# A change to a kernel

A Trainium2 kernel in Tile for eight cores. Each change is traced through the code before it is run; then its result is given, and at the end why.

## The inputs

From the reference program:

~~~python
D_MODEL = 1024
BATCH = 1
SEQ = 1024
DEPTH = 1
D_MIX = 2 * D_MODEL
D_SSM = D_MIX // 2
SSM_HEAD_DIM = 64
SSM_HEADS = D_SSM // SSM_HEAD_DIM
SSM_GROUPS = 2
SSM_HEADS_PER_GROUP = SSM_HEADS // SSM_GROUPS
D_STATE = 128
D_CONV = 5
CHUNK = 128
D_XBC = D_SSM + 2 * SSM_GROUPS * D_STATE
D_ATTN = D_MIX - D_SSM
ATTN_HEADS = 8
ATTN_HEAD_DIM = D_ATTN // ATTN_HEADS // 2
ATTN_V_DIM = 2 * ATTN_HEAD_DIM
Q_BLOCK = 128
D_IN_PROJ = D_SSM + D_XBC + 2 * SSM_HEADS + 4 * D_ATTN
ALPHA = (2.0 * DEPTH) ** 0.25
BETA = (8.0 * DEPTH) ** -0.25
LN_EPS = 1e-5
RMS_EPS = 1e-5
kernel_name = "hybrid_ssd_diffattn_deepnorm_encoder"
_first_inputs = setup_float32
_narrow_inputs = setup_float32
~~~

The reference program's inputs, by name, type and shape, before any split over the cores:

~~~text
x: bfloat16 [1, 1024, 1024]
ln_emb_g: bfloat16 [1024]
ln_emb_b: bfloat16 [1024]
w_in: bfloat16 [1, 1024, 6688]
conv_w: bfloat16 [1, 5, 1536]
conv_b: bfloat16 [1, 1536]
A_log_fwd: bfloat16 [1, 16]
A_log_bwd: bfloat16 [1, 16]
dt_bias_fwd: bfloat16 [1, 16]
dt_bias_bwd: bfloat16 [1, 16]
D_skip: bfloat16 [1, 16]
ssm_norm_g: bfloat16 [1, 1024]
lambda_q1: bfloat16 [1, 64]
lambda_k1: bfloat16 [1, 64]
lambda_q2: bfloat16 [1, 64]
lambda_k2: bfloat16 [1, 64]
subln_g: bfloat16 [1, 128]
w_out: bfloat16 [1, 2048, 1024]
ln_g: bfloat16 [1, 1024]
ln_b: bfloat16 [1, 1024]
~~~

## The kernel

This version passes the check below.

~~~python
import numpy as np
import ml_dtypes
import concourse.bass as bass
from concourse import mybir
AF = mybir.ActivationFunctionType
ALU = mybir.AluOpType
AX = mybir.AxisListType
BF = mybir.dt.bfloat16
F32 = mybir.dt.float32
ALLC = ("core_a", "core_b", "hbm")
GROUPS = [list(range(8))]
ALPHA = 2.0 ** 0.25
EPS = 1e-5
LAM_INIT = 0.8 - 0.6
GUARD = 3600.0
def input_shard_spec():
    return {
        "x": (None, ALLC, None),
        "A_log_fwd": (None, ALLC),
        "A_log_bwd": (None, ALLC),
        "dt_bias_fwd": (None, ALLC),
        "dt_bias_bwd": (None, ALLC),
        "D_skip": (None, ALLC),
    }
def _const_tables():
    pos = np.arange(1024)
    blk, off = pos // 128, pos % 128
    qrow = np.zeros((64, 1024), np.float32)
    for i in range(8):
        ind = (blk == i).astype(np.float32)
        qrow[i] = ind
        qrow[8 + i] = ind
        qrow[16 + i] = ind * off
    krow = np.zeros((8, 64, 1024), np.float32)
    dtile = np.zeros((8, 128, 128), np.float32)
    ar = np.arange(128)
    for h in range(8):
        slope = 2.0 ** -(h + 1)
        for i in range(8):
            s = np.sign(i - blk).astype(np.float32)
            krow[h, i] = -slope * s * 128 * (i - blk)
            krow[h, 8 + i] = slope * s * off
            krow[h, 16 + i] = -slope * s
        krow[h, 32:40] = 1.0
        dtile[h] = -slope * np.abs(ar[:, None] - ar[None, :])
    up = (ar[:, None] <= ar[None, :]).astype(np.float32)
    lo = (ar[:, None] >= ar[None, :]).astype(np.float32)
    misc = np.concatenate([np.eye(128, dtype=np.float32), up, lo, ((ar[:, None] % 32) == np.arange(8)[None, :]).astype(np.float32)], axis=1)
    b = ml_dtypes.bfloat16
    return qrow.astype(b), krow.astype(b), dtile.astype(b), misc.astype(b), np.concatenate([np.eye(128, dtype=np.float32), up, lo, np.ones((128, 128), np.float32)], axis=1)
def kernel(tc, ins, outs):
    nc = tc.nc
    out = outs[0]
    qrow_n, krow_n, dtile_n, misc_n, miscf_n = _const_tables()
    qrow_d = nc.inline_tensor(qrow_n, name="c_qrow")
    krow_d = nc.inline_tensor(krow_n, name="c_krow")
    dtile_d = nc.inline_tensor(dtile_n, name="c_dtile")
    misc_d = nc.inline_tensor(misc_n, name="c_misc")
    miscf_d = nc.inline_tensor(miscf_n, name="c_miscf")
    scr = nc.dram_tensor("scr_rows", [32, 128], F32)
    x, w_in, w_out = ins["x"], ins["w_in"], ins["w_out"]
    pid = nc.sync.partition_id()
    grp = pid // 4
    vpid = nc.vector.partition_id()
    import contextlib
    with contextlib.ExitStack() as st:
        pool = st.enter_context(tc.sbuf_pool(name="sb", bufs=1))
        wk = st.enter_context(tc.sbuf_pool(name="wk", bufs=2))
        pa = st.enter_context(tc.psum_pool(name="pa", bufs=2))
        pb = st.enter_context(tc.psum_pool(name="pb", bufs=4))
        st.enter_context(nc.allow_non_contiguous_dma(reason="column slices"))
        st.enter_context(nc.allow_low_precision(reason="bf16 kernel"))
        SHARE = {"res": "xt", "xt": "xt", "E": "g8b", "sq2": "pT0", "us": "g2", "R0": "ga4", "R1": "ga5","R2":"ga6","R3":"ga7", "fin": "hT", "hw": "g4a", "H0": "g4a", "H1": "wxs", "wbc": "g4b", "wqk": "g4c", "xe": "g4b", "usq": "g4c",
                 "bca": "g8", "rows": "g8", "dg": "g4d", "cbm": "g4d", "wtm": "g6", "yt": "g6", "xp": "g2", "u": "g2", "uT": "hTr0", "xsT": "g2c", "yT": "g2c"}
        def T(name, shape, dt=BF):
            return pool.tile(shape, dt, name=name, tag=SHARE.get(name, name))
        def PA(dt=F32):
            return pa.tile([128, 1024], dt, name="psa", tag="A")
        def PB(shape, dt=F32):
            return pb.tile(shape, dt, name="psb", tag="B")
        ms = tc.manual_schedule()
        st.enter_context(ms)
        xt = T("xt", [128, 1024])
        nc.sync.dma_start(out=xt[:], in_=x[0, :, :])
        smr = T("smr", [64, 128])
        nc.scalar.dma_start(out=smr[0:8, :], in_=ins["ln_emb_g"][:].rearrange("(k p) -> k p", p=128))
        nc.scalar.dma_start(out=smr[8:16, :], in_=ins["ln_emb_b"][:].rearrange("(k p) -> k p", p=128))
        cmisc = T("cmisc", [128, 392])
        nc.scalar.dma_start(out=cmisc[:], in_=misc_d[:, :])
        ident, upm, lom = cmisc[:, 0:128], cmisc[:, 128:256], cmisc[:, 256:384]
        bmask = cmisc[:, 384:392]
        smc = T("smc", [32, 128])
        def wslice(col, n=128):
            return w_in[0, :, bass.ds(col, n)].rearrange("(k p) c -> p k c", p=128)
        wxs = T("wxs", [128, 8, 128])
        nc.sync.dma_start(out=wxs[:], in_=wslice(1024 + 128 * pid))
        wbc = T("wbc", [128, 8, 256])
        nc.sync.dma_start(out=wbc[:, :, 0:128], in_=wslice(2048 + 128 * grp))
        nc.sync.dma_start(out=wbc[:, :, 128:256], in_=wslice(2304 + 128 * grp))
        for j, col in enumerate((128 * pid, 1024 + 128 * grp, 1280 + 128 * grp)):
            nc.sync.dma_start(out=smc[5 * j:5 * j + 5, :], in_=ins["conv_w"][0, :, bass.ds(col, 128)])
            nc.sync.dma_start(out=smc[15 + j:16 + j, :], in_=ins["conv_b"][0:1, bass.ds(col, 128)])
        neghalf = T("neghalf", [128, 8], F32)
        nc.gpsimd.memset(neghalf[:], -0.5)
        hT = T("hT", [128, 10, 8, 128])
        nc.gpsimd.memset(hT[:, 0], 0.0)
        nc.gpsimd.memset(hT[:, 9], 0.0)
        va = T("va", [128, 8, 130])
        nc.gpsimd.memset(va[:, :, 128:130], 1.0)
        oq = T("oq", [128, 4])
        nc.gpsimd.memset(oq[:], 0.0)
        nc.gpsimd.memset(oq[:, 0:1], 1.0)
        nc.gpsimd.memset(oq[:, 3:4], 1.0)
        mx32 = T("mx32", [32, 32], F32)
        nc.gpsimd.memset(mx32[:], 0.0)
        xp = T("xp", [128, 1028])
        nc.gpsimd.memset(xp[:, 0:2], 0.0)
        nc.gpsimd.memset(xp[:, 1026:1028], 0.0)
        def rsqrt(dst, src, n, scale):
            tmp = wk.tile([128, n], F32, name="rs_t%d" % n)
            nc.vector.tensor_scalar(tmp[:], src, scale, EPS, op0=ALU.mult, op1=ALU.add)
            nc.gpsimd.tensor_tensor(dst, tmp[:], neghalf[:, 0:n], op=ALU.pow)
        st1 = T("st1", [128, 2, 6], F32)
        mv1 = T("mv1", [128, 2], F32)
        rs1 = T("rs1", [128, 1], F32)
        for i in range(2):
            nc.vector.bn_stats(st1[:, i, :], xt[:, i * 512:(i + 1) * 512])
        nc.vector.bn_aggr(mv1[:], st1[:].rearrange("p a b -> p (a b)"))
        rsqrt(rs1[:], mv1[:, 1:2], 1, 1.0)
        pwm = PA()
        for i in range(10):
            nc.tensor.matmul(pwm[:, 0:512], lhsT=hT[:, 0, 0, :], rhs=hT[:, 0, 0:4, :], start=True, stop=True)
        pgb = PB([128, 64], BF)
        nc.tensor.transpose(pgb[:, 0:16], smr[0:16, :], ident[0:16, 0:16])
        gb = T("gb", [128, 16], F32)
        nc.vector.tensor_copy(gb[:], pgb[:, 0:16])
        xn = T("xn", [128, 1024])
        hTr = [T("hTr%d" % q, [128, 4, 128]) for q in range(2)]
        ptx = [PB([128, 512], BF) for q in range(2)]
        for s in range(2):
            nc.vector.tensor_scalar(xn[:, s * 512:(s + 1) * 512], xt[:, s * 512:(s + 1) * 512], mv1[:, 0:1], rs1[:], op0=ALU.subtract, op1=ALU.mult)
            for k in range(4):
                nc.tensor.transpose(ptx[s][:, k * 128:(k + 1) * 128], xn[:, (4 * s + k) * 128:(4 * s + k + 1) * 128], ident)
        for k in range(4):
            nc.vector.tensor_scalar(hTr[0][:, k, :], ptx[0][:, k * 128:(k + 1) * 128], gb[:, k:k + 1], gb[:, 8 + k:9 + k], op0=ALU.mult, op1=ALU.add)
            nc.scalar.activation(hTr[1][:, k, :], ptx[1][:, k * 128:(k + 1) * 128], AF.Identity, bias=gb[:, 12 + k:13 + k], scale=gb[:, 4 + k:5 + k])
        NCH = 4
        ch = [hT[:, 1:9, 2 * s:2 * s + 2, :].rearrange("p r k t -> p r (k t)") for s in range(NCH)]
        with tc.collective(replica_groups=GROUPS, shared_outs=list(ch), sems=NCH) as cc:
            for s in range(NCH):
                n = cc.remote_dma_broadcast_einops(ch[s], hTr[s // 2][:, 2 * (s % 2):2 * (s % 2) + 2, :].rearrange("p k t -> p (k t)"), remote_sem=cc.sems[s], repeat="R p f -> S p R f")
                cc.wait_inc(cc.sems[s], n, acquire=[ch[s]])
        psm = PB([128, 64], BF)
        nc.tensor.transpose(psm[:, 0:18], smc[0:18, :], ident[0:18, 0:18])
        cwc = T("cwc", [128, 18], F32)
        nc.vector.tensor_copy(cwc[:], psm[:, 0:18])
        wqk = T("wqk", [128, 8, 256])
        wtm = T("wtm", [128, 8, 384])
        wdt = T("wdt", [128, 8, 32])
        nc.gpsimd.tensor_copy(wdt[0:1, 0, 0:1], hT[0:1, 1, 0, 0:1])
        dg = T("dg", [128, 3, 5, 128])
        for j in (0, 1, 2):
            for k in range(5):
                nc.gpsimd.tensor_scalar(dg[:, j, k, :], ident, cwc[:, 5 * j + k:5 * j + k + 1], 1.0, op0=ALU.mult, op1=ALU.mult)
        nc.sync.dma_start(out=wdt[:], in_=w_in[0, :, 2560:2592].rearrange("(k p) c -> p k c", p=128))
        par = T("par", [128, 10])
        for j, n in enumerate(("A_log_fwd", "A_log_bwd", "dt_bias_fwd", "dt_bias_bwd", "D_skip")):
            nc.sync.dma_start(out=par[:, 2 * j:2 * j + 2], in_=ins[n][0:1, :].to_broadcast([128, 2]))
        nc.sync.dma_start(out=wqk[:, :, 0:128], in_=wslice(2592 + 128 * pid))
        cmf = T("cmf", [128, 512], F32)
        nc.sync.dma_start(out=cmf[:], in_=miscf_d[:, :])
        identf, upf, lof, onesf = (cmf[:, i * 128:(i + 1) * 128] for i in range(4))
        nc.sync.dma_start(out=wqk[:, :, 128:256], in_=wslice(3616 + 128 * pid))
        nc.sync.dma_start(out=wtm[:, :, 0:128], in_=wslice(5664 + 128 * pid))
        nc.sync.dma_start(out=wtm[:, :, 128:256], in_=wslice(0 + 128 * pid))
        nc.sync.dma_start(out=wtm[:, :, 256:384], in_=wslice(4640 + 128 * pid))
        qa = [T("qa0", [128, 1024]), T("qa1", [128, 1024])]
        ka = [T("ka0", [128, 1024]), T("ka1", [128, 1024])]
        def hrhs(k, half):
            return hT[:, 1 + 4 * half:5 + 4 * half, k, :]
        psx = PA()
        for s in range(4):
            for half in range(2):
                for k in range(2 * s, 2 * s + 2):
                    nc.tensor.matmul(psx[:, half * 512:(half + 1) * 512], lhsT=wxs[:, k, :], rhs=hrhs(k, half), start=(k == 0), stop=(k == 7))
        w4 = vpid % 4
        hw = T("hw", [128, 8, 260])
        for s in range(2):
            ks = slice(4 * s, 4 * s + 4)
            for a in range(2):
                nc.vector.tensor_copy(hw[:, ks, 2 + a * 128:130 + a * 128], hT[:, bass.ds(2 * w4 + 1 + a, 1), ks, :].rearrange("p r k t -> p (r k) t"))
            nc.vector.tensor_copy(hw[:, ks, 0:2], hT[:, bass.ds(2 * w4, 1), ks, 126:128].rearrange("p r k t -> p (r k) t"))
            nc.vector.tensor_copy(hw[:, ks, 258:260], hT[:, bass.ds(2 * w4 + 3, 1), ks, 0:2].rearrange("p r k t -> p (r k) t"))
        nc.scalar.copy(xp[:, 2:514], psx[:, 0:512])
        nc.scalar.copy(xp[:, 514:1026], psx[:, 512:1024])
        wd4 = T("wd4", [128, 8, 4])
        nc.vector.tensor_copy(wd4[:].rearrange("p k (d h) -> p k d h", d=2),
                              wdt[:].rearrange("p k (d h) -> p k d h", d=2)[:, :, :, bass.ds(2 * vpid, 2)])
        psd = PB([128, 512])
        psdv = psd[:, 0:32].rearrange("p (t j) -> p t j", j=4)
        for t in range(8):
            for k in range(8):
                nc.tensor.matmul(psdv[:, t, :], lhsT=hT[:, 1 + t, k, :], rhs=wd4[:, k, :], start=(k == 0), stop=(k == 7))
        nc.scalar.preload_act_table_set("natural_log_exp_and_others")
        dtx = T("dtx", [128, 4, 8], F32)
        nc.vector.tensor_tensor(dtx[:], psd[:, 0:32].rearrange("p (t j) -> p j t", j=4), par[:, 4:8].unsqueeze(2).to_broadcast([128, 4, 8]), op=ALU.add)
        dta_ = T("dtabs", [128, 32], F32)
        dtxf = dtx[:].rearrange("p a b -> p (a b)")
        nc.vector.scalar_tensor_tensor(dta_[:], in0=dtxf, scalar=-1.0, in1=dtxf, op0=ALU.mult, op1=ALU.max)
        aneg = T("aneg", [128, 4], F32)
        nc.scalar.activation(aneg[:], par[:, 0:4], AF.Exp)
        nc.vector.tensor_scalar(aneg[:], aneg[:], -1.0, None, op0=ALU.mult)
        bcp = T("bcp", [128, 2, 260])
        for j in range(2):
            ps = PB([128, 260])
            for k in range(8):
                nc.tensor.matmul(ps[:], lhsT=wbc[:, k, j * 128:(j + 1) * 128], rhs=hw[:, k, :], start=(k == 0), stop=(k == 7))
            nc.vector.tensor_copy(bcp[:, j, :], ps[:])
        bco = T("bco", [128, 2, 256])
        bca = T("bca", [128, 8, 512])
        bcT = T("bcT", [128, 4, 2, 256])
        vgrp = vpid // 4
        def BT(c):
            return bcT[:, c // 2, 0, (c % 2) * 128:(c % 2) * 128 + 128]
        def CT(c):
            return bcT[:, c // 2, 1, (c % 2) * 128:(c % 2) * 128 + 128]
        xtm = T("xtm", [128, 8, 128])
        btm = T("btm", [128, 8, 128])
        cbm = T("cbm", [128, 2, 8, 128])
        xsT = T("xsT", [128, 1024])
        def bconv(j):
            ps = PB([128, 256])
            for k in range(5):
                nc.tensor.matmul(ps[:], lhsT=dg[:, 1 + j, k, :], rhs=bcp[:, j, k:k + 256], start=(k == 0), stop=(k == 4))
            nc.scalar.activation(bco[:, j, :], ps[:], AF.Silu, bias=cwc[:, 16 + j:17 + j])
        psxc = PA()
        def xconv_mm(half):
            for k in range(5):
                nc.tensor.matmul(psxc[:, half * 512:(half + 1) * 512], lhsT=dg[:, 0, k, :], rhs=xp[:, k + half * 512:k + half * 512 + 512], start=(k == 0), stop=(k == 4))
        def xconv_act():
            nc.scalar.activation(xsT[:], psxc[:], AF.Silu, bias=cwc[:, 15:16])
        def proj_half(ps, j, half, k0=0, k1=8):
            for k in range(k0, k1):
                nc.tensor.matmul(ps[:, half * 512:(half + 1) * 512], lhsT=wqk[:, k, j * 128:(j + 1) * 128], rhs=hrhs(k, half), start=(k == 0), stop=(k == 7))
        nc.scalar.activation(dta_[:], dta_[:], AF.Exp, scale=-1.0)
        nc.scalar.activation(dta_[:], dta_[:], AF.Ln, bias=1.0)
        dt = T("dt", [128, 4, 8], F32)
        dtf = dt[:].rearrange("p a b -> p (a b)")
        nc.vector.scalar_tensor_tensor(dtf, in0=dtxf, scalar=0.0, in1=dta_[:], op0=ALU.max, op1=ALU.add)
        dtA = T("dtA", [128, 4, 8], F32)
        nc.vector.tensor_tensor(dtA[:], dt[:], aneg[:].unsqueeze(2).to_broadcast([128, 4, 8]), op=ALU.mult)
        dtAf = dtA[:].rearrange("p a b -> p (a b)")
        lnd = T("lnd", [128, 32], F32)
        nc.vector.tensor_scalar(lnd[:], dtf, 1e-30, None, op0=ALU.max)
        nc.scalar.activation(lnd[:], lnd[:], AF.Ln)
        xconv_mm(0)
        ps = PB([128, 64])
        nc.tensor.matmul(ps[:, 0:16], lhsT=upf, rhs=dtAf[:, 0:16], start=True, stop=True)
        nc.tensor.matmul(ps[:, 16:32], lhsT=lof, rhs=dtAf[:, 16:32], start=True, stop=True)
        nc.tensor.matmul(ps[:, 32:64], lhsT=onesf, rhs=dtAf, start=True, stop=True)
        cs = T("cs", [128, 64], F32)
        nc.vector.tensor_copy(cs[:], ps[:])
        xconv_mm(1)
        csT = PB([32, 128])
        nc.tensor.transpose(csT[:], cs[:, 0:32], identf)
        csr = T("csr", [32, 128], F32)
        nc.vector.tensor_copy(csr[:], csT[:])
        nc.sync.dma_start(out=scr[:, :], in_=csr[:])
        al = T("al", [128, 32], F32)
        nc.vector.tensor_tensor(al[:], cs[:, 0:32], lnd[:], op=ALU.subtract)
        tmp32 = T("tmp32", [128, 32], F32)
        nc.vector.tensor_tensor(tmp32[:], cs[:, 32:64], al[:], op=ALU.subtract)
        ee = T("ee", [128, 96], F32)
        nc.scalar.activation(ee[:, 64:96], tmp32[:], AF.Exp)
        nc.scalar.activation(ee[:, 0:64], cs[:], AF.Exp)
        ee3 = ee[:].rearrange("p (a c) -> p a c", c=8)
        nc.scalar.preload_act_table_set("silu_and_others")
        bconv(0)
        bconv(1)
        with tc.collective(replica_groups=GROUPS, shared_outs=[bca[:]], sems=1) as cc:
            (r,) = cc.sems
            n = cc.remote_dma_broadcast_einops(bca[:], bco[:].rearrange("p a b -> p (a b)"), remote_sem=r, repeat="R p f -> S p R f")
            cc.wait_inc(r, n, acquire=[bca[:]])
        xconv_act()
        nc.scalar.preload_act_table_set("exp_and_others")
        R = [T("R%d" % j, [128, 8, 128], F32) for j in range(4)]
        scf = scr[:, :].rearrange("a b -> (a b)").unsqueeze(0)
        for j in range(4):
            nc.sync.dma_start(out=R[j][:].rearrange("p a b -> p (a b)"), in_=scf[:, j * 1024:(j + 1) * 1024].to_broadcast([128, 1024]))
        nc.sync.dma_start(out=qa[0][64:128, :], in_=qrow_d[:, :])
        nc.sync.dma_start(out=qa[1][0:64, :], in_=qrow_d[:, :])
        kr = krow_d[bass.ds(pid, 1), :, :].rearrange("a p c -> (a p) c")
        nc.sync.dma_start(out=ka[0][64:128, :], in_=kr)
        nc.sync.dma_start(out=ka[1][0:64, :], in_=kr)
        dtile = T("dtile", [128, 128])
        nc.sync.dma_start(out=dtile[:], in_=dtile_d[bass.ds(pid, 1), :, :].rearrange("a p c -> (a p) c"))
        lqk = T("lqk", [128, 4, 64])
        for j, n in enumerate(("lambda_q1", "lambda_k1", "lambda_q2", "lambda_k2")):
            nc.sync.dma_start(out=lqk[:, j, :], in_=ins[n][0:1, :].to_broadcast([128, 64]))
        smg = T("smg", [16, 128])
        nc.sync.dma_start(out=smg[0:8, :], in_=ins["ssm_norm_g"][0, :].rearrange("(k p) -> k p", p=128))
        nc.sync.dma_start(out=smg[8:9, :], in_=ins["subln_g"][0:1, :])
        rows = T("rows", [128, 4, 1024])
        for j, n in enumerate(("ln_emb_g", "ln_emb_b")):
            nc.sync.dma_start(out=rows[:, j, :], in_=ins[n][:].unsqueeze(0).to_broadcast([128, 1024]))
        for j, n in enumerate(("ln_g", "ln_b")):
            nc.sync.dma_start(out=rows[:, 2 + j, :], in_=ins[n][0:1, :].to_broadcast([128, 1024]))
        wo = T("wo", [128, 16, 1024])
        for j in range(4):
            nc.sync.dma_start(out=wo[:, 4 * j:4 * j + 4, :], in_=w_out[0, 512 * j:512 * (j + 1), :].rearrange("(k p) c -> p k c", p=128))
        def EX(j4):
            for j in range(8):
                jj = 8 * j4 + j
                nc.vector.tensor_scalar(R[j4][:, j, :], R[j4][:, j, :], al[:, jj:jj + 1], lnd[:, jj:jj + 1], op0=ALU.subtract, op1=ALU.min)
        E = T("E", [128, 32, 128])
        def EE(j4):
            nc.scalar.activation(E[:, 8 * j4:8 * j4 + 8, :], R[j4][:], AF.Exp)
        EX(0)
        psq = PA()
        proj_half(psq, 0, 0)
        proj_half(psq, 0, 1)
        ps = PB([128, 1024], BF)
        for c in range(8):
            nc.tensor.transpose(ps[:, c * 128:(c + 1) * 128], xsT[:, c * 128:(c + 1) * 128], ident)
        nc.vector.tensor_copy(xtm[:].rearrange("p c f -> p (c f)"), ps[:])
        xe = T("xe", [128, 8, 2, 128])
        x4 = xtm[:].rearrange("p c (h q) -> p c h q", h=2)
        for d in range(2):
            for h in range(2):
                s2 = ee3[:, 8 + 2 * d + h, :].unsqueeze(2).to_broadcast([128, 8, 64])
                nc.gpsimd.tensor_tensor(xe[:, :, d, h * 64:(h + 1) * 64], x4[:, :, h, :], s2, op=ALU.mult)
        xD = T("xD", [128, 8, 128])
        for h in range(2):
            nc.gpsimd.tensor_tensor(xD[:, :, h * 64:(h + 1) * 64], x4[:, :, h, :], par[:, 8 + h:9 + h].unsqueeze(2).to_broadcast([128, 8, 64]), op=ALU.mult)
        sq2 = T("sq2", [128, 2, 1024])
        sqq, sqk = sq2[:, 0, :], sq2[:, 1, :]
        nc.scalar.mul(qa[0][0:64, :], psq[0:64, :], 0.125)
        nc.scalar.mul(qa[1][64:128, :], psq[64:128, :], 0.125)
        nc.scalar.activation(sqq, psq[:], AF.Square, scale=0.125)
        nc.vector.tensor_copy(bcT[:].rearrange("p w a t -> p w (a t)"), bca[:, bass.ds(4 * vgrp, 4), :])
        EX(1)
        psk = PA()
        proj_half(psk, 1, 0)
        proj_half(psk, 1, 1)
        nc.scalar.activation(sqk, psk[:], AF.Square)
        nc.scalar.copy(ka[1][64:128, :], psk[64:128, :])
        nc.scalar.copy(ka[0][0:64, :], psk[0:64, :])
        def EM(j4):
            nc.vector.tensor_tensor(E[:, 8 * j4:8 * j4 + 8, :], E[:, 8 * j4:8 * j4 + 8, :], cbm[:, j4 // 2], op=ALU.mult)
        H = [T("H%d" % d, [128, 8, 128]) for d in range(2)]
        nc.gpsimd.memset(H[0][:, 0, :], 0.0)
        nc.gpsimd.memset(H[1][:, 7, :], 0.0)
        stps = [T("ss%d" % q, [128, 2, 256]) for q in range(4)]
        def ST(q):
            ps = PB([128, 2, 256])
            for c in range(2):
                nc.tensor.matmul(ps[:, c, :], lhsT=btm[:, 2 * q + c, :], rhs=xe[:, 2 * q + c, :, :].rearrange("p d f -> p (d f)"), start=True, stop=True)
            nc.scalar.copy(stps[q][:], ps[:])
        def HREC(k, d):
            src = (k - 1) if d == 0 else (8 - k)
            dst = k if d == 0 else (7 - k)
            eng = nc.vector
            for h in range(2):
                eng.scalar_tensor_tensor(
                    H[d][:, dst, h * 64:(h + 1) * 64], in0=H[d][:, src, h * 64:(h + 1) * 64],
                    scalar=ee3[:, 4 + 2 * d + h, src:src + 1],
                    in1=stps[src // 2][:, src % 2, d * 128 + h * 64:d * 128 + (h + 1) * 64], op0=ALU.mult, op1=ALU.add)
        gz = T("gz", [128, 8, 256])
        nlam = T("nlam", [128, 1], F32)
        fl = T("fl", [1, 1], mybir.dt.int32)
        mt = T("mt", [32, 32], F32)
        pst_ = {}
        zh_ = [T("zh%d" % i, [128, 256]) for i in range(2)]
        def TM(t):
            ps = PB([128, 384])
            for k in range(8):
                nc.tensor.matmul(ps[:], lhsT=hT[:, 1 + t, k, :], rhs=wtm[:, k, :], start=(k == 0), stop=(k == 7))
            pst_[t] = ps
        def TME(t):
            ps = pst_[t]
            nc.scalar.activation(gz[:, t, :], ps[:, 0:256], AF.Tanh, scale=0.5)
            zh = zh_[t % 2]
            nc.scalar.mul(zh[:], ps[:, 0:256], 0.5)
            nc.gpsimd.tensor_tensor(gz[:, t, :], gz[:, t, :], zh[:], op=ALU.mult)
            nc.gpsimd.tensor_tensor(gz[:, t, :], gz[:, t, :], zh[:], op=ALU.add)
            nc.vector.tensor_copy(va[:, t, 0:128], ps[:, 256:384])
        EE(0)
        TM(0)
        EX(2)
        TME(0)
        EE(1)
        TM(1)
        TME(1)
        psn = PA()
        for half in range(2):
            hs = slice(half * 512, (half + 1) * 512)
            nc.tensor.matmul(psn[0:2, hs], lhsT=oq[:, 0:2], rhs=sqq[:, hs], start=True, stop=False)
            nc.tensor.matmul(psn[0:2, hs], lhsT=oq[:, 2:4], rhs=sqk[:, hs], start=False, stop=True)
        ps = PB([128, 1024], BF)
        for c in range(8):
            nc.tensor.transpose(ps[:, c * 128:(c + 1) * 128], BT(c), ident)
        nc.vector.tensor_copy(btm[:].rearrange("p c f -> p (c f)"), ps[:])
        TM(2)
        TME(2)
        nc.vector.tensor_reduce(mx32[0:2, 0:1], psn[0:2, :], axis=AX.X, op=ALU.max)
        nc.vector.transpose(mt[:], mx32[:])
        nc.vector.tensor_scalar(fl[:], mt[0:1, 0:1], mt[0:1, 1:2], GUARD, op0=ALU.mult, op1=ALU.is_gt)
        ST(0)
        ST(3)
        TM(3)
        TME(3)
        HREC(1, 0)
        HREC(1, 1)
        ST(1)
        ST(2)
        for q in range(2):
            ps = PB([128, 4, 128])
            for c in range(4):
                nc.tensor.matmul(ps[:, c, :], lhsT=BT(4 * q + c), rhs=CT(4 * q + c), start=True, stop=True)
            for d, m in enumerate((upm, lom)):
                nc.vector.tensor_tensor(cbm[:, d, 4 * q:4 * q + 4, :], ps[:], m.unsqueeze(1).to_broadcast([128, 4, 128]), op=ALU.mult)
        TM(4)
        TME(4)
        HREC(2, 0)
        HREC(2, 1)
        HREC(3, 0)
        HREC(3, 1)
        EX(3)
        EE(2)
        TM(5)
        TME(5)
        HREC(4, 0)
        HREC(4, 1)
        TM(6)
        TME(6)
        EE(3)
        HREC(5, 0)
        HREC(5, 1)
        TM(7)
        TME(7)
        rv = nc.values_load(fl[0:1, 0:1], engines=[mybir.EngineType.PE, mybir.EngineType.DVE], min_val=0, max_val=1, skip_runtime_bounds_check_because="flag is 0 or 1")
        mxc = T("mxc", [128, 128], F32)
        mrow = T("mrow", [128, 128])
        with tc.If(rv > 0):
            nc.vector.memset(mxc[:], 0.0)
            for r_, base in ((0, 96), (1, 32)):
                for i in range(8):
                    ps = PA()
                    for half in range(2):
                        nc.tensor.matmul(ps[:, half * 512:(half + 1) * 512], lhsT=qa[r_][:, i * 128:(i + 1) * 128], rhs=ka[r_][:, half * 512:(half + 1) * 512], start=True, stop=True)
                    nc.tensor.matmul(ps[:, i * 128:(i + 1) * 128], lhsT=ident, rhs=dtile[:], start=False, stop=True, skip_group_check=True)
                    nc.vector.tensor_reduce(mxc[:, base + i:base + i + 1], ps[:], axis=AX.X, op=ALU.max)
            ps = PB([128, 128])
            nc.tensor.transpose(ps[:], mxc[:], identf)
            nc.vector.tensor_scalar(mrow[:], ps[:], -1.0, None, op0=ALU.mult)
            for r_, base in ((0, 96), (1, 32)):
                nc.vector.tensor_tensor(qa[r_][base:base + 8, :].rearrange("p (b t) -> p b t", b=8),
                                        mrow[base:base + 8, :].unsqueeze(1).to_broadcast([8, 8, 128]),
                                        bmask[base:base + 8, :].unsqueeze(2).to_broadcast([8, 8, 128]), op=ALU.mult)
        pT = [T("pT%d" % h_, [128, 8, 2, 512]) for h_ in range(2)]
        def S(half, J):
            ps = PA()
            for r_ in range(2):
                o_ = ps[:, r_ * 512:(r_ + 1) * 512]
                nc.tensor.matmul(o_, lhsT=ka[r_][:, J * 128:(J + 1) * 128], rhs=qa[r_][:, half * 512:(half + 1) * 512], start=True, stop=True)
                if J // 4 == half:
                    jj = J % 4
                    nc.tensor.matmul(ps[:, r_ * 512 + jj * 128:r_ * 512 + (jj + 1) * 128], lhsT=ident, rhs=dtile[:], start=False, stop=True, skip_group_check=True)
            nc.scalar.activation(pT[half][:, J, :, :].rearrange("p a b -> p (a b)"), ps[:], AF.Exp)
        o_all = T("o_all", [128, 8, 128])
        ssq = T("ssq", [128, 8], F32)
        rs_o = T("rs_o", [128, 8], F32)
        ya = T("ya", [128, 8, 128])
        av_ = {}
        def AVM(i, r_):
            half, ii = i // 4, i % 4
            if r_ == 0:
                av_[i] = PB([128, 2, 256])
            ps = av_[i]
            for J in range(8):
                nc.tensor.matmul(ps[:, r_, 0:129], lhsT=pT[half][:, J, r_, ii * 128:(ii + 1) * 128], rhs=va[:, J, 0:129], start=(J == 0), stop=(J == 7))
        def AV(i):
            AVM(i, 0)
            AVM(i, 1)
            AVE(i)
        def AVE(i):
            ps = av_[i]
            rr = wk.tile([128, 2], F32, name="rr")
            nc.vector.reciprocal(rr[:], ps[:, :, 128])
            t1 = wk.tile([128, 128], F32, name="t1")
            if True:
                nc.vector.tensor_scalar(t1[:], ps[:, 1, 0:128], rr[:, 1:2], nlam[:], op0=ALU.mult, op1=ALU.mult)
            nc.vector.scalar_tensor_tensor(o_all[:, i, :], in0=ps[:, 0, 0:128], scalar=rr[:, 0:1], in1=t1[:], op0=ALU.mult, op1=ALU.add)
            sq = wk.tile([128, 128], BF, name="sq")
            nc.scalar.activation(sq[:], o_all[:, i, :], AF.Square, accum_out=ssq[:, i:i + 1])
        epsc = T("epsc", [128, 1], F32)
        nc.gpsimd.memset(epsc[:], EPS)
        def arsqrt(dst, src, scale):
            nc.scalar.activation(dst, src, AF.Ln, bias=epsc[:], scale=scale)
            nc.scalar.activation(dst, dst, AF.Exp, scale=-0.5)
        def YA(i0, i1):
            arsqrt(rs_o[:, i0:i1], ssq[:, i0:i1], 1.0 / 128)
            for i in range(i0, i1):
                nc.vector.scalar_tensor_tensor(ya[:, i, :], in0=o_all[:, i, :], scalar=rs_o[:, i:i + 1], in1=gz[:, i, 0:128], op0=ALU.mult, op1=ALU.mult)
        yt = T("yt", [128, 8, 2, 128])
        def YOFF(q):
            ps = PB([128, 2, 4, 64])
            for c in range(2):
                cc_ = 2 * q + c
                for d in range(2):
                    nc.tensor.matmul(ps[:, c, 2 * d:2 * d + 2, :].rearrange("p a b -> p (a b)"), lhsT=CT(cc_), rhs=H[d][:, cc_, :], start=True, stop=True)
            for c in range(2):
                cc_ = 2 * q + c
                nc.vector.tensor_tensor(yt[:, cc_, :, :].rearrange("p d (h f) -> p (d h) f", h=2), ps[:, c, :, :],
                                        ee3[:, 0:4, cc_].unsqueeze(2).to_broadcast([128, 4, 64]), op=ALU.mult)
        u = T("u", [128, 8, 128])
        def YD(q):
            ps = PB([128, 4, 128])
            sl = slice(4 * q, 4 * q + 4)
            nc.tensor.matmul(ps[:].rearrange("p c f -> p (c f)"), lhsT=ident, rhs=xD[:, sl, :].rearrange("p c f -> p (c f)"), start=True, stop=False, skip_group_check=True)
            for c in range(4):
                cc_ = 4 * q + c
                for d in range(2):
                    for h in range(2):
                        nc.tensor.matmul(ps[:, c, h * 64:(h + 1) * 64], lhsT=E[:, (2 * d + h) * 8 + cc_, :], rhs=xtm[:, cc_, h * 64:(h + 1) * 64], start=False, stop=False, skip_group_check=True)
            for d in range(2):
                nc.tensor.matmul(ps[:], lhsT=ident, rhs=yt[:, sl, d, :], start=False, stop=(d == 1), skip_group_check=True)
            nc.vector.tensor_tensor(u[:, sl, :], ps[:], gz[:, sl, 128:256], op=ALU.mult)
        hres = T("hres", [128, 1024], F32)
        nc.gpsimd.tensor_tensor(hres[:], xn[:], rows[:, 0, :], op=ALU.mult)
        nc.gpsimd.tensor_tensor(hres[:], hres[:], rows[:, 1, :], op=ALU.add)
        nc.gpsimd.tensor_scalar(hres[:], hres[:], ALPHA, 1.0, op0=ALU.mult, op1=ALU.mult)
        for k in range(6, 8):
            HREC(k, 0)
            HREC(k, 1)
        EM(0)
        S(0, 0)
        S(0, 1)
        YOFF(0)
        EM(1)
        S(0, 2)
        YOFF(1)
        EM(2)
        S(0, 3)
        YOFF(2)
        EM(3)
        S(0, 4)
        YOFF(3)
        S(0, 5)
        YD(0)
        S(0, 6)
        YD(1)
        lm = T("lm", [128, 2, 64], F32)
        nc.vector.tensor_tensor(lm[:], lqk[:, 0:4:2, :], lqk[:, 1:4:2, :], op=ALU.mult)
        lsum = T("lsum", [128, 2], F32)
        nc.vector.tensor_reduce(lsum[:], lm[:], axis=AX.X, op=ALU.add)
        nc.scalar.activation(lsum[:], lsum[:], AF.Exp)
        nc.vector.tensor_tensor(nlam[:], lsum[:, 1:2], lsum[:, 0:1], op=ALU.subtract)
        nc.vector.tensor_scalar(nlam[:], nlam[:], -LAM_INIT, None, op0=ALU.add)
        pst = PB([128, 1024], BF)
        for c in range(8):
            nc.tensor.transpose(pst[:, c * 128:(c + 1) * 128], u[:, c, :], ident)
        uT = T("uT", [128, 8, 128])
        nc.vector.tensor_copy(uT[:].rearrange("p c f -> p (c f)"), pst[:])
        uR = T("uR", [128, 8, 128])
        with tc.collective(replica_groups=GROUPS, shared_outs=[uR[:]], sems=1) as cc:
            (r,) = cc.sems
            n = cc.remote_dma_broadcast_einops(uR[:], uT[:], remote_sem=r, rearrange="R p S f -> S p R f")
            cc.wait_inc(r, n, acquire=[uR[:]])
        psg = PB([128, 16], BF)
        nc.tensor.transpose(psg[:, 0:9], smg[0:9, :], ident[0:9, 0:9])
        gsf = T("gsf", [128, 9], F32)
        nc.vector.tensor_copy(gsf[:], psg[:, 0:9])
        nc.vector.tensor_scalar(gsf[:, 8:9], gsf[:, 8:9], 1.0 - LAM_INIT, None, op0=ALU.mult)
        usq = T("usq", [128, 8, 128])
        us = T("us", [128, 8, 128])
        S(0, 7)
        nc.gpsimd.tensor_tensor(usq[:], uR[:], uR[:], op=ALU.mult)
        for j in range(8):
            nc.gpsimd.tensor_scalar(us[:, j, :], uR[:, j, :], gsf[:, j:j + 1], 1.0, op0=ALU.mult, op1=ALU.mult)
        for J in range(8):
            S(1, J)
            AVM(J // 2, J % 2)
            if J % 2:
                AVE(J // 2)
        psr = PB([128, 2])
        for g in range(2):
            for j in range(4):
                nc.tensor.matmul(psr[:, g:g + 1], lhsT=usq[:, 4 * g + j, :], rhs=va[:, 0, 128:129], start=(j == 0), stop=(j == 3))
        nc.scalar.preload_act_table_set("natural_log_exp_and_others")
        rs_u = T("rs_u", [128, 2], F32)
        arsqrt(rs_u[:], psr[:], 1.0 / 512)
        AV(4)
        YA(0, 4)
        AV(5)
        AV(6)
        AV(7)
        YA(4, 8)
        def SSMOUT(g):
            ps = PA()
            for hf in range(2):
                for j in range(4):
                    nc.tensor.matmul(ps[:, hf * 512:(hf + 1) * 512], lhsT=us[:, 4 * g + j, :], rhs=wo[:, 4 * g + j, hf * 512:(hf + 1) * 512], start=(j == 0), stop=(j == 3))
            return ps
        pg0 = SSMOUT(0)
        psy = PB([128, 1024], BF)
        for c in range(8):
            nc.tensor.transpose(psy[:, c * 128:(c + 1) * 128], ya[:, c, :], ident)
        yT = T("yT", [128, 8, 128])
        nc.vector.tensor_scalar(yT[:].rearrange("p c f -> p (c f)"), psy[:], gsf[:, 8:9], None, op0=ALU.mult)
        yR = T("yR", [128, 8, 128])
        with tc.collective(replica_groups=GROUPS, shared_outs=[yR[:]], sems=1) as cc:
            (r,) = cc.sems
            n = cc.remote_dma_broadcast_einops(yR[:], yT[:], remote_sem=r, rearrange="R p S f -> S p R f")
            cc.wait_inc(r, n, acquire=[yR[:]])
        pg1 = SSMOUT(1)
        for g, ps in ((0, pg0), (1, pg1)):
            nc.vector.scalar_tensor_tensor(hres[:], in0=ps[:], scalar=rs_u[:, g:g + 1], in1=hres[:], op0=ALU.mult, op1=ALU.add)
        ps = PA()
        st2 = T("st2", [128, 2, 6], F32)
        for hf in range(2):
            for j in range(8):
                nc.tensor.matmul(ps[:, hf * 512:(hf + 1) * 512], lhsT=yR[:, j, :], rhs=wo[:, 8 + j, hf * 512:(hf + 1) * 512], start=(j == 0), stop=(j == 7))
            nc.vector.tensor_tensor(hres[:, hf * 512:(hf + 1) * 512], ps[:, hf * 512:(hf + 1) * 512], hres[:, hf * 512:(hf + 1) * 512], op=ALU.add)
            nc.vector.bn_stats(st2[:, hf, :], hres[:, hf * 512:(hf + 1) * 512])
        mv2 = T("mv2", [128, 2], F32)
        rs2 = T("rs2", [128, 1], F32)
        nc.vector.bn_aggr(mv2[:], st2[:].rearrange("p a b -> p (a b)"))
        arsqrt(rs2[:], mv2[:, 1:2], 1.0)
        nc.vector.scalar_tensor_tensor(hres[:], in0=hres[:], scalar=mv2[:, 0:1], in1=rows[:, 2, :], op0=ALU.subtract, op1=ALU.mult)
        res = T("res", [128, 1024])
        nc.vector.scalar_tensor_tensor(res[:], in0=hres[:], scalar=rs2[:], in1=rows[:, 3, :], op0=ALU.mult, op1=ALU.add)
        fin = T("fin", [128, 8, 1024])
        with tc.collective(replica_groups=GROUPS, shared_outs=[fin[:]], sems=1) as cc:
            (r,) = cc.sems
            n = cc.remote_dma_broadcast_einops(fin[:], res[:], remote_sem=r, repeat="R p f -> S p R f")
            cc.wait_inc(r, n, acquire=[fin[:]])
        orr = out[0, :, :].rearrange("(t p) d -> p t d", p=128)
        for t in range(4):
            (nc.sync if t % 2 == 0 else nc.scalar).dma_start(out=orr[:, 2 * t:2 * t + 2, :], in_=fin[:, 2 * t:2 * t + 2, :])
~~~

## The check

Each version is built for the chip and then run in the instruction-level simulator with its race detector on. The run must end, and the outputs must be finite and agree with the reference within bounds. A version can fail by a data race, a semaphore race, a deadlock, NaN or inf, wrong values, a read of memory that it has not written, or a refusal by the build. The simulator fills memory that was never written with NaN and refuses most reads of bytes that still belong to an earlier tile. Tile gives a tile its slot at its first write; tiles of one tag take their slots in the order in which the code first writes them, while other ready work may be reordered; a deadlock over slots is found when the kernel is built.

## Change 1, to the kernel above

~~~diff
--- before.py
+++ after.py
@@ -2,6 +2,7 @@
 import ml_dtypes
 import concourse.bass as bass
 from concourse import mybir
+from concourse.libnrt import PhysicalAddress, get_dma_mask_from_physical, logical_to_physical_core_id
 AF = mybir.ActivationFunctionType
 ALU = mybir.AluOpType
 AX = mybir.AxisListType
@@ -70,7 +71,7 @@
         pb = st.enter_context(tc.psum_pool(name="pb", bufs=4))
         st.enter_context(nc.allow_non_contiguous_dma(reason="column slices"))
         st.enter_context(nc.allow_low_precision(reason="bf16 kernel"))
-        SHARE = {"res": "xt", "xt": "xt", "E": "g8b", "sq2": "pT0", "us": "g2", "R0": "ga4", "R1": "ga5","R2":"ga6","R3":"ga7", "fin": "hT", "hw": "g4a", "H0": "g4a", "H1": "wxs", "wbc": "g4b", "wqk": "g4c", "xe": "g4b", "usq": "g4c",
+        SHARE = {"res0": "xt", "xt": "xt", "E": "g8b", "sq2": "pT0", "us": "g2", "R0": "ga4", "R1": "ga5","R2":"ga6","R3":"ga7", "fin0": "hT", "fin1": "pT0", "hw": "g4a", "H0": "g4a", "H1": "wxs", "wbc": "g4b", "wqk": "g4c", "xe": "g4b", "usq": "g4c",
                  "bca": "g8", "rows": "g8", "dg": "g4d", "cbm": "g4d", "wtm": "g6", "yt": "g6", "xp": "g2", "u": "g2", "uT": "hTr0", "xsT": "g2c", "yT": "g2c"}
         def T(name, shape, dt=BF):
             return pool.tile(shape, dt, name=name, tag=SHARE.get(name, name))
@@ -386,25 +387,25 @@
             nc.vector.tensor_copy(va[:, t, 0:128], ps[:, 256:384])
         EE(0)
         TM(0)
-        EX(2)
         TME(0)
-        EE(1)
-        TM(1)
-        TME(1)
         psn = PA()
         for half in range(2):
             hs = slice(half * 512, (half + 1) * 512)
             nc.tensor.matmul(psn[0:2, hs], lhsT=oq[:, 0:2], rhs=sqq[:, hs], start=True, stop=False)
             nc.tensor.matmul(psn[0:2, hs], lhsT=oq[:, 2:4], rhs=sqk[:, hs], start=False, stop=True)
+        nc.vector.tensor_reduce(mx32[0:2, 0:1], psn[0:2, :], axis=AX.X, op=ALU.max)
+        nc.vector.transpose(mt[:], mx32[:])
+        nc.vector.tensor_scalar(fl[:], mt[0:1, 0:1], mt[0:1, 1:2], GUARD, op0=ALU.mult, op1=ALU.is_gt)
+        EE(1)
+        TM(1)
+        TME(1)
         ps = PB([128, 1024], BF)
         for c in range(8):
             nc.tensor.transpose(ps[:, c * 128:(c + 1) * 128], BT(c), ident)
         nc.vector.tensor_copy(btm[:].rearrange("p c f -> p (c f)"), ps[:])
         TM(2)
         TME(2)
-        nc.vector.tensor_reduce(mx32[0:2, 0:1], psn[0:2, :], axis=AX.X, op=ALU.max)
-        nc.vector.transpose(mt[:], mx32[:])
-        nc.vector.tensor_scalar(fl[:], mt[0:1, 0:1], mt[0:1, 1:2], GUARD, op0=ALU.mult, op1=ALU.is_gt)
+        EX(2)
         ST(0)
         ST(3)
         TM(3)
@@ -413,31 +414,6 @@
         HREC(1, 1)
         ST(1)
         ST(2)
-        for q in range(2):
-            ps = PB([128, 4, 128])
-            for c in range(4):
-                nc.tensor.matmul(ps[:, c, :], lhsT=BT(4 * q + c), rhs=CT(4 * q + c), start=True, stop=True)
-            for d, m in enumerate((upm, lom)):
-                nc.vector.tensor_tensor(cbm[:, d, 4 * q:4 * q + 4, :], ps[:], m.unsqueeze(1).to_broadcast([128, 4, 128]), op=ALU.mult)
-        TM(4)
-        TME(4)
-        HREC(2, 0)
-        HREC(2, 1)
-        HREC(3, 0)
-        HREC(3, 1)
-        EX(3)
-        EE(2)
-        TM(5)
-        TME(5)
-        HREC(4, 0)
-        HREC(4, 1)
-        TM(6)
-        TME(6)
-        EE(3)
-        HREC(5, 0)
-        HREC(5, 1)
-        TM(7)
-        TME(7)
         rv = nc.values_load(fl[0:1, 0:1], engines=[mybir.EngineType.PE, mybir.EngineType.DVE], min_val=0, max_val=1, skip_runtime_bounds_check_because="flag is 0 or 1")
         mxc = T("mxc", [128, 128], F32)
         mrow = T("mrow", [128, 128])
@@ -457,6 +433,31 @@
                 nc.vector.tensor_tensor(qa[r_][base:base + 8, :].rearrange("p (b t) -> p b t", b=8),
                                         mrow[base:base + 8, :].unsqueeze(1).to_broadcast([8, 8, 128]),
                                         bmask[base:base + 8, :].unsqueeze(2).to_broadcast([8, 8, 128]), op=ALU.mult)
+        for q in range(2):
+            ps = PB([128, 4, 128])
+            for c in range(4):
+                nc.tensor.matmul(ps[:, c, :], lhsT=BT(4 * q + c), rhs=CT(4 * q + c), start=True, stop=True)
+            for d, m in enumerate((upm, lom)):
+                nc.vector.tensor_tensor(cbm[:, d, 4 * q:4 * q + 4, :], ps[:], m.unsqueeze(1).to_broadcast([128, 4, 128]), op=ALU.mult)
+        TM(4)
+        TME(4)
+        HREC(2, 0)
+        HREC(2, 1)
+        HREC(3, 0)
+        HREC(3, 1)
+        EE(2)
+        EX(3)
+        TM(5)
+        TME(5)
+        HREC(4, 0)
+        HREC(4, 1)
+        TM(6)
+        TME(6)
+        HREC(5, 0)
+        HREC(5, 1)
+        EE(3)
+        TM(7)
+        TME(7)
         pT = [T("pT%d" % h_, [128, 8, 2, 512]) for h_ in range(2)]
         def S(half, J):
             ps = PA()
@@ -499,7 +500,6 @@
             nc.scalar.activation(dst, src, AF.Ln, bias=epsc[:], scale=scale)
             nc.scalar.activation(dst, dst, AF.Exp, scale=-0.5)
         def YA(i0, i1):
-            arsqrt(rs_o[:, i0:i1], ssq[:, i0:i1], 1.0 / 128)
             for i in range(i0, i1):
                 nc.vector.scalar_tensor_tensor(ya[:, i, :], in0=o_all[:, i, :], scalar=rs_o[:, i:i + 1], in1=gz[:, i, 0:128], op0=ALU.mult, op1=ALU.mult)
         yt = T("yt", [128, 8, 2, 128])
@@ -590,12 +590,23 @@
         nc.scalar.preload_act_table_set("natural_log_exp_and_others")
         rs_u = T("rs_u", [128, 2], F32)
         arsqrt(rs_u[:], psr[:], 1.0 / 512)
+        arsqrt(rs_o[:, 0:4], ssq[:, 0:4], 1.0 / 128)
+        psy = [PB([128, 512], BF) for q in range(2)]
+        yT = T("yT", [128, 8, 128])
         AV(4)
+        AVM(5, 0)
+        AVM(5, 1)
         YA(0, 4)
-        AV(5)
+        AVE(5)
         AV(6)
+        for c in range(4):
+            nc.tensor.transpose(psy[0][:, c * 128:(c + 1) * 128], ya[:, c, :], ident)
+        arsqrt(rs_o[:, 4:6], ssq[:, 4:6], 1.0 / 128)
         AV(7)
-        YA(4, 8)
+        nc.vector.tensor_scalar(yT[:, 0:4, :].rearrange("p c f -> p (c f)"), psy[0][:], gsf[:, 8:9], None, op0=ALU.mult)
+        YA(4, 6)
+        arsqrt(rs_o[:, 6:8], ssq[:, 6:8], 1.0 / 128)
+        YA(6, 8)
         def SSMOUT(g):
             ps = PA()
             for hf in range(2):
@@ -603,11 +614,9 @@
                     nc.tensor.matmul(ps[:, hf * 512:(hf + 1) * 512], lhsT=us[:, 4 * g + j, :], rhs=wo[:, 4 * g + j, hf * 512:(hf + 1) * 512], start=(j == 0), stop=(j == 3))
             return ps
         pg0 = SSMOUT(0)
-        psy = PB([128, 1024], BF)
-        for c in range(8):
-            nc.tensor.transpose(psy[:, c * 128:(c + 1) * 128], ya[:, c, :], ident)
-        yT = T("yT", [128, 8, 128])
-        nc.vector.tensor_scalar(yT[:].rearrange("p c f -> p (c f)"), psy[:], gsf[:, 8:9], None, op0=ALU.mult)
+        for c in range(4, 8):
+            nc.tensor.transpose(psy[1][:, (c - 4) * 128:(c - 3) * 128], ya[:, c, :], ident)
+        nc.vector.tensor_scalar(yT[:, 4:8, :].rearrange("p c f -> p (c f)"), psy[1][:], gsf[:, 8:9], None, op0=ALU.mult)
         yR = T("yR", [128, 8, 128])
         with tc.collective(replica_groups=GROUPS, shared_outs=[yR[:]], sems=1) as cc:
             (r,) = cc.sems
@@ -627,14 +636,33 @@
         rs2 = T("rs2", [128, 1], F32)
         nc.vector.bn_aggr(mv2[:], st2[:].rearrange("p a b -> p (a b)"))
         arsqrt(rs2[:], mv2[:, 1:2], 1.0)
-        nc.vector.scalar_tensor_tensor(hres[:], in0=hres[:], scalar=mv2[:, 0:1], in1=rows[:, 2, :], op0=ALU.subtract, op1=ALU.mult)
-        res = T("res", [128, 1024])
-        nc.vector.scalar_tensor_tensor(res[:], in0=hres[:], scalar=rs2[:], in1=rows[:, 3, :], op0=ALU.mult, op1=ALU.add)
-        fin = T("fin", [128, 8, 1024])
-        with tc.collective(replica_groups=GROUPS, shared_outs=[fin[:]], sems=1) as cc:
-            (r,) = cc.sems
-            n = cc.remote_dma_broadcast_einops(fin[:], res[:], remote_sem=r, repeat="R p f -> S p R f")
-            cc.wait_inc(r, n, acquire=[fin[:]])
+        res = [T("res%d" % h, [128, 512]) for h in range(2)]
+        fin = [T("fin%d" % h, [128, 8, 512]) for h in range(2)]
+        nb = T("nb", [128, 1], F32)
+        g2, b2 = rows[:, 2, :], rows[:, 3, :]
+        nc.vector.scalar_tensor_tensor(hres[:, 0:512], in0=hres[:, 0:512], scalar=mv2[:, 0:1], in1=g2[:, 0:512], op0=ALU.subtract, op1=ALU.mult)
+        nc.vector.scalar_tensor_tensor(nb[:], in0=mv2[:, 0:1], scalar=-1.0, in1=rs2[:], op0=ALU.mult, op1=ALU.mult)
+        nc.scalar.activation(res[1][:], hres[:, 512:1024], AF.Identity, bias=nb[:], scale=rs2[:])
+        nc.vector.scalar_tensor_tensor(res[0][:], in0=hres[:, 0:512], scalar=rs2[:], in1=b2[:, 0:512], op0=ALU.mult, op1=ALU.add)
+        nc.vector.tensor_tensor(res[1][:], res[1][:], g2[:, 512:1024], op=ALU.mult)
+        nc.vector.tensor_tensor(res[1][:], res[1][:], b2[:, 512:1024], op=ALU.add)
+        with tc.collective(replica_groups=GROUPS, shared_outs=[fin[0][:], fin[1][:]], sems=2) as cc:
+            for arm in tc.SwitchCoreId([mybir.EngineType.Pool], n=128):
+                rank = arm.logical % 8
+                dst = logical_to_physical_core_id(arm.logical - rank, arm.node_id_4, trn_type="TRN2")
+                pad = PhysicalAddress.from_phys(dst, node_id=arm.node_id_4)
+                mask = get_dma_mask_from_physical(int(arm) % 128, dst)
+                for h in range(2):
+                    cc.remote_dma(fin[h][:, rank, :], res[h][:], remote_sem=cc.sems[h], pid=pad.pnc, routing_id=pad.rid, dma_engine_mask=mask)
+                if rank == 0:
+                    for h in range(2):
+                        tot = 0
+                        for r in range(8):
+                            src = logical_to_physical_core_id(arm.logical + r, arm.node_id_4, trn_type="TRN2")
+                            tot += get_dma_mask_from_physical(src, dst).bit_count()
+                        cc.wait_inc(cc.sems[h], tot, acquire=[fin[h][:]])
         orr = out[0, :, :].rearrange("(t p) d -> p t d", p=128)
-        for t in range(4):
-            (nc.sync if t % 2 == 0 else nc.scalar).dma_start(out=orr[:, 2 * t:2 * t + 2, :], in_=fin[:, 2 * t:2 * t + 2, :])
+        with tc.If(pid == 0):
+            for h in range(2):
+                for t in range(2):
+                    nc.sync.dma_start(out=orr[:, 4 * t:4 * t + 4, 512 * h:512 * (h + 1)], in_=fin[h][:, 4 * t:4 * t + 4, :])
~~~

### Trace

1. Hunks in order.
- Import of three address helpers.
- `SHARE`: `res0` takes tag `xt`, `fin0` takes `hT`, `fin1` takes `pT0`; `res1` and `nb` get tags of their own.
- `EX(2)`, `psn`, the flag reduction and `EE(1)`/`TM(1)` are reordered.
- The `values_load` and the `If` move ahead of the `cbm` block and of `TM(4)` to `TM(7)`; `EE(2)`/`EX(3)` and `EE(3)`/`HREC(5)` swap.
- `YA` loses its `arsqrt`, which is called outside on columns 0:4, 4:6 and 6:8; `psy` becomes two half tiles; `yT` is written in two halves.
- The tail: `res` and `fin` become halves, normalised by two routes; the broadcast becomes per-core `cc.remote_dma` to rank 0; the output DMA sits under `tc.If(pid == 0)`.

2. Does the new `EX`/`EE` order keep each table complete before its exponent? `EX(0)` and `EX(1)` stand before `EE(0)` and `EE(1)`. `EX(2)` now follows `TME(2)`, and `EE(2)` comes after `TME(4)` and `HREC(3, 1)`. `EX(3)` follows `EE(2)`, and `EE(3)` follows `HREC(5, 1)`. Each `EE(j)` reads only `R[j]`, so all four pairs are in order.

3. Are the flag's operands ready at the new place? `psn` reads `sqq` and `sqk`, both ScalarE Squares written before `EE(0)`. `oq` is set by memsets, and `mx32` is cleared whole before its `[0:2, 0:1]` write. `mt` and `fl` follow, and `rv` is loaded after `ST(2)`. `psn` is the third PA tile after `psxc`; its slot needs `psq`, whose three readers are issued earlier. Nothing there waits on later code.

4. Can the `If` starve for PSUM slots, or read late data? It reads `qa`, `ka`, `dtile`, `ident`, `identf` and `bmask`, all written earlier. Its PA tiles follow `psk` and `psn`, whose readers are issued before it. Its one PB tile follows `ST(3)`, `TM(3)`, `ST(1)` and `ST(2)`; their evacuations, `nc.scalar.copy(stps[q][:], ps[:])` and the lines of `TME(3)`, are also before it. Only PE and DVE work is inside, which matches `engines=[...PE, ...DVE]`. `S(0, 0)`, the reader of the altered `qa`, is still after it.

5. Does anything after the `If` miss its data? `cbm` shares `g4d` with `dg`, whose readers are `xconv_mm` and `bconv`, long issued. `EM(0)` is after all of `cbm` and all `EE`. `HREC(1, 0)` uses `stps[0]`, `HREC(1, 1)` uses source 7, so `stps[3]`; `HREC(2, 1)` uses source 6 and `HREC(4, 0)` source 3 in `stps[1]`. All four `ST` precede steps 2 and up.

6. The attention tail, as PE order: AVM 4, AVM 5, AVM 6, four transposes into `psy[0]`, AVM 7, `SSMOUT(0)`, four into `psy[1]`. PB slots after `psr`: AV 4, 5, 6 and `psy[0]` occupy four, so AV 7 wants AV 4's slot. `AVE(4)` frees it and needs only AVM 4. `psy[0]` needs `ya` 0 to 3, which `YA(0, 4)` writes on DVE after `AVE(4)` and before `AVE(5)`. DVE does not wait on AV 7 before that, so there is no cycle. `psy[1]` needs AV 5's slot, freed by `AVE(5)`.

7. Is `rs_o` ever read before it is written? Columns 0:4 come from `ssq` 0 to 3, accumulated in the loop over `J`. Columns 4:6 come after the Squares of `AVE(4)` and `AVE(5)`; 6:8 come after `AV(7)`. `YA(0, 4)`, `YA(4, 6)` and `YA(6, 8)` each follow their `arsqrt`. `yT` is filled 0:4 then 4:8, before the collective reads it whole; its `g2c` predecessor `xsT` was last read by the transposes into `xtm`. The `psy` halves are 1 KiB, within one bank.

8. Space is near the limit, so the tags are added per partition with 32-byte rounding. Through `xn`: 36576. `hTr0`, `hTr1`, `cwc`, `g4c`, `g6`, `wdt`, `g4d`, `par`, `cmf`: 56672. `qa`, `ka`, `g4a`, `wd4` and the small dt tiles, `bcp`, `bco`: 71456. `g8`, `bcT`, `xtm`, `btm`, `g2c`: 89888. dt tiles through `ee`: 91680. `R`: 108064. `dtile`, `lqk`, `smg`, `wo`: 141856. `g8b`, `xD`, `ss`, `gz`: 160288. Small tiles, `zh`, `mxc`, `mrow`: 162272. `pT0` and `pT1`: 195040. `o_all`, `ssq`, `rs_o`, `ya`, `epsc`, `hres`: 203328. `lm` through `rs2`: 208192. Pool `wk`: 1664, giving 209856. The change adds 1024 for `res1` and 32 for `nb`: 210912. The Trainium skill's SBUF page gives 224 KiB less 16 KiB, 212992 bytes. It fits by about 2 KiB.

9. Are the shared slots free for the new tenants? `fin0` is 8*512*2 = 8192 bytes in the 20480 of `hT`; `TM(7)` is the last reader of `hT`. `fin1` is 8192 in the 16384 of `pT0`; AVM 0 to 3 are its last readers. The order in `pT0` is `sq2`, `pT0`, `fin1`. `sq2` is read by `psn`, before `S(0, 0)`. `res0` follows `xt`, last read when `xn` was made.

10. The arithmetic of the halves. Half 0: (h - mean)*g2, then *rs2 + b2. Half 1: `nb` = -mean*rs2, Identity gives rs2*h + nb, then *g2, + b2. Both equal the LayerNorm. `hres[:, 512:1024]` is not altered by the new half-0 line. The extra bf16 roundings in half 1 are a few parts in a thousand. ScalarE and VectorE operands here are all SBUF, and `nb` and `rs2` are legal `[128, 1]` fp32 operands.

11. The remote part. Each arm has `rank = arm.logical % 8` and sends `res[h]` to `fin[h][:, rank, :]` at logical core `arm.logical - rank`. Ranks 0, 3 and 7 fill rows 0, 3 and 7; all eight rows of both halves are written on rank 0. Does the awaited total match? The sender's mask is from `int(arm) % 128` to `dst`; the receiver sums `bit_count()` of the mask from each `src` to the same `dst`, one semaphore per half, so the count agrees if a send adds one per engine in the mask. That builder detail, the meaning of `int(arm)`, and the readiness handshake for `remote_dma` are not printed. The full total is awaited, which agrees with the DMA page's rule that only the full count means all data landed.

12. Do the other cores hang or race? They receive nothing in `fin`, and their arms contain no `wait_inc`. Their output DMA is skipped by `tc.If(pid == 0)`, so `fin` is never read there. On core 0 the two `h` by two `t` copies cover tiles 0:4 and 4:8 and both column halves, every element once. The acquire in the Pool arm precedes the `nc.sync` reads in code, and Tile supplies that dependence.

13. What of `out` on cores 1 to 7? Previously every core wrote the full array; now only one does. Whether the check compares every core's copy is not in the printed lines. Were it so, unwritten NaN would appear.

14. Weighing: no certain fault is met in the reordering, slots, space or arithmetic. The riskiest new access is the remote write into `fin[h]` on rank 0, closed by `cc.wait_inc(cc.sems[h], tot, acquire=[fin[h][:]])`. Remaining doubt lies in unwritten outputs on seven cores and in the unprinted collective interface. The forecast is a pass.

Verdict before the run: it passes the check (chance of passing: 70 in 100).

### Result

The version passed the check.

## Why change 1 passed

A near version read memory that it had not written, or went out of bounds:

~~~text
concourse.bass_interp.WorkerFailure: Worker process crashed during simulation: 2 (exit code 1), 3 (exit code 1), 4 (exit code 1), 6 (exit code 1), 7 (exit code 1), 8 (exit code 1)
Worker 2 raised RuntimeError: Attempt to read data for sbuf tensor fin0_1354 (id: 134) accessed memory that's potentially conflicting with
- hT_133 (line 77, id: 13)
(The other workers' errors are in this exception's `raised`, and on stderr.)
~~~

From that version to this one:

~~~diff
--- before.py
+++ after.py
@@ -663,5 +663,6 @@
                         cc.wait_inc(cc.sems[h], tot, acquire=[fin[h][:]])
         orr = out[0, :, :].rearrange("(t p) d -> p t d", p=128)
-        for h in range(2):
-            for t in range(2):
-                (nc.sync if t == 0 else nc.scalar).dma_start(out=orr[:, 4 * t:4 * t + 4, 512 * h:512 * (h + 1)], in_=fin[h][:, 4 * t:4 * t + 4, :])
+        with tc.If(pid == 0):
+            for h in range(2):
+                for t in range(2):
+                    nc.sync.dma_start(out=orr[:, 4 * t:4 * t + 4, 512 * h:512 * (h + 1)], in_=fin[h][:, 4 * t:4 * t + 4, :])
~~~

The weakest place is the output copy. Every arm sends both halves to `arm.logical - rank`, so for this group only rank 0 receives anything in `fin[0]` and `fin[1]`. On the other seven cores no printed instruction fills them. `fin0` shares tag `hT` and `fin1` shares `pT0`, so on those cores the bytes are the earlier tenants'.

The line that keeps this right is `with tc.If(pid == 0):`, with all four copies on `nc.sync`, the engine from which `pid` was read. The near version differs only there: it ran the four copies on every core, over `nc.sync` and `nc.scalar`. Worker 2 was refused at `fin0_1354` against `hT_133`, exactly that tag pair. Six workers are listed; that workers are numbered from 1, with worker 1 as rank 0, is likely, not printed.

The rule is the check's: most reads of bytes that still belong to an earlier tile are refused, as this one was in the near version. On rank 0 the reads are legal because `acquire=[fin[h][:]]` makes later reads there wait for `tot`, summed over eight sources. The wait is declared only in arms where `rank == 0`, and a reader after the join waits for the largest count over the arms. The other cores' copies sit inside the `If` and do not run.

On a chip. No chip run of this version is shown, and a pass in the simulator leaves that open.

The trace in hindsight. The forecast was right. Step 12 decided it: the other cores receive nothing, and the `If` means that `fin` is not read there. It named the guard, and step 9 named the shared slots, though neither joined them into the refused read that the near version shows. The space sum of step 8 recounts to 210912 against about 208 KiB, leaving about 1,900 bytes.

Step 11 left the engine count, `int(arm)` and the readiness handshake to unprinted builder code. The pass shows that the sends and `tot` agreed in the simulator and that its race detector reported nothing on that path. Step 13's doubt is settled for this check: it passes although cores 1 to 7 do not write `out`.

To carry over. When a broadcast to all cores becomes a send to one rank, check that every later read of the receive buffer is confined to that rank, above all where the buffer shares a tag with an earlier tile.
